# A change to a kernel

A Trainium2 kernel in Tile. Each change is traced through the code before it is run; then its result is given, and at the end why.

## The inputs

From the reference program:

~~~python
D_MODEL = 1024
BATCH = 1
SEQ = 512
DEPTH = 1
N_META = 16
HGRN_HEADS = 8
HGRN_EXPAND = 128
HGRN_FDIM = HGRN_HEADS * HGRN_EXPAND
HGRN_VDIM = D_MODEL
HGRN_HEAD_V = HGRN_VDIM // HGRN_HEADS
CONV_DIM = D_MODEL
CONV_WIDTH = 3
D_FF = 2816
FFN_CONV_WIDTH = 3
CHUNK = 64
EPS = 1e-6
IN_SIZES = (HGRN_FDIM,
            HGRN_FDIM,
            HGRN_VDIM,
            HGRN_VDIM,
            CONV_DIM,
            CONV_DIM,
            CONV_DIM,
            D_MODEL,
            D_MODEL)
IN_TOTAL = sum(IN_SIZES)
kernel_name = "hgrn2_shortconv_gated_hybrid"
_drawn_inputs = setup_inputs
def setup_inputs(seed: int = 0) -> dict:
    key = jax.random.key(seed)
    ks = jax.random.split(key, 16)
    f32 = jnp.float32
    nrm = lambda k, shape, s: jax.random.normal(k, shape, f32) * s
    return {
        "x": nrm(ks[0], (BATCH, SEQ, D_MODEL), 1.0),
        "meta_tokens": nrm(ks[1], (N_META, D_MODEL), 1.0),
        "lb_param": nrm(ks[2], (DEPTH + 1, HGRN_FDIM), 0.1),
        "attn_norm_w": 1.0 + nrm(ks[3], (DEPTH, D_MODEL), 0.02),
        "w_in": nrm(ks[4], (DEPTH, D_MODEL, IN_TOTAL), D_MODEL ** -0.5),
        "hgrn_norm_w": 1.0 + nrm(ks[5], (DEPTH, HGRN_HEAD_V), 0.02),
        "conv_w": nrm(ks[6], (DEPTH, CONV_WIDTH, CONV_DIM), CONV_WIDTH ** -0.5),
        "w_out": nrm(ks[7], (DEPTH, D_MODEL, D_MODEL), D_MODEL ** -0.5),
        "ffn_norm_w": 1.0 + nrm(ks[8], (DEPTH, D_MODEL), 0.02),
        "w_up": nrm(ks[9], (DEPTH, D_MODEL, 2 * D_FF), D_MODEL ** -0.5),
        "ffn_conv_w": nrm(ks[10], (DEPTH, FFN_CONV_WIDTH, D_FF), FFN_CONV_WIDTH ** -0.5),
        "ffn_conv_b": nrm(ks[11], (DEPTH, D_FF), 0.02),
        "w_down": nrm(ks[12], (DEPTH, D_FF, D_MODEL), D_FF ** -0.5),
        "final_norm_w": 1.0 + nrm(ks[13], (D_MODEL,), 0.02),
    }
def setup_inputs(seed=0):
    import zlib
    import numpy as np
    out = dict(_drawn_inputs(seed))
    spreads = {}
    factors = {'lb_param': 8.0,
     'attn_norm_w': 2.991,
     'hgrn_norm_w': 31.369,
     'ffn_norm_w': 15.833,
     'ffn_conv_b': 21.591,
     'final_norm_w': 7.51}
    for name, (base, spread) in spreads.items():
        noise = np.random.default_rng([zlib.crc32(name.encode()), seed]).standard_normal(out[name].shape)
        drawn = base * np.exp(spread * noise) if base else spread * noise
        out[name] = __import__('jax').numpy.asarray(drawn.astype(out[name].dtype))
    for name, factor in factors.items():
        out[name] = (out[name] * factor).astype(out[name].dtype)
    return out
~~~

## The kernel

This version passes the check below. Parts that the changes do not touch are left out, as marked.

~~~python
from contextlib import ExitStack
import concourse.bass as bass
import concourse.tile as tile
from concourse import mybir
from concourse._compat import with_exitstack
F32 = mybir.dt.float32
F32R = mybir.dt.float32r
I32 = mybir.dt.int32
AF = mybir.ActivationFunctionType
ALU = mybir.AluOpType
PSUM = bass.MemoryType.PSUM
P = 128
D = 1024
KT = D // P
NMETA = 16
SEQ = 512
L = NMETA + SEQ
T0 = 14
LT = L - T0
TC = 12
LC = L - TC
DFF = 2816
NF = DFF // P
EPS = 1e-6
NCH = SEQ // P
QW = 192
WARM = 40
# ... lines 28 to 40 stand in the diff
               ("lb0", 8), ("lb1", 8)):
    PAR[_n] = (_o, _w)
    _o += _w
NPAR = _o
@with_exitstack
def block_kernel(ctx: ExitStack, tc: tile.TileContext, xT, par, wts, pairs, ident, masks, finw, out):
# ... lines 47 to 60 stand in the diff
        next_unit[0] += 1
        raw = wpool.tile([P, KT, P], F32, name=f"wr{u}", tag="wr")
        n = KT // parts
        return raw, [lambda i=i: nc.sync.dma_start(raw[:, i:i + n, :], wts[u, :, i:i + n, :])
                     for i in range(0, KT, n)]
    def split_unit(raw, parts=1):
        h = whl.tile([P, KT, P], F32R, name="wh", tag="wh")
        lo = whl.tile([P, KT, P], F32R, name="wl", tag="wl")
        n = KT // parts
        def part(i):
            act.copy(h[:, i:i + n, :], raw[:, i:i + n, :])
            dve.tensor_tensor(lo[:, i:i + n, :], raw[:, i:i + n, :], h[:, i:i + n, :].bitcast(F32),
                              op=ALU.subtract)
        return h, lo, [lambda i=i: part(i) for i in range(0, KT, n)]
    def load_unit():
        raw, loads = fetch()
        h, lo, parts = split_unit(raw)
        loads[0]()
        parts[0]()
        return h, lo
    def mm3(ps, wh, wl, rh, rl, spans, first, last):
        at = 512 - (spans[0][1] - spans[0][0]) if len(spans) > 1 else 0
        outs = []
        for a, b in spans:
            outs.append((ps[:, at:at + b - a], a, b))
            at += b - a
        for o, a, b in outs:
            pe.matmul(o, wh, rh[:, a:b], start=first, stop=False)
            pe.matmul(o, wh, rl[:, a:b], start=False, stop=False)
        for o, a, b in outs:
            pe.matmul(o, wl, rh[:, a:b], start=False, stop=last)
    def res(ps, spans):
        n0 = spans[0][1] - spans[0][0]
        at = 512 - n0 if len(spans) > 1 else 0
        return ps[:, at:at + spans[-1][1] - spans[0][0]]
    pending = []
    beat = [0, 5]
    def tick():
        beat[0] += 1
# ... lines 100 to 106 stand in the diff
        turn[0] += 1
        return pool.tile([P, 1024], F32, name="psm", tag="psm")
    def mtile(rh, rl, spans, unit=None):
        h, lo = unit or load_unit()
        ps = new_ps()
        for k in range(KT):
            mm3(ps, h[:, k, :], lo[:, k, :], rh[k], rl[k], spans, k == 0, k == KT - 1)
            tick()
        return ps
    FULL = ((0, L // 2), (L // 2, L))
    PART = ((T0, T0 + 256), (T0 + 256, L))
    CONV = ((TC, TC + LC // 2), (TC + LC // 2, L))
    LATE = ((0, 256), (256, LT))
    def split(dst_h, dst_l, src):
        act.copy(dst_h, src)
        dve.tensor_tensor(dst_l, src, dst_h.bitcast(F32), op=ALU.subtract)
    def split_scaled(dst_h, dst_l, src, w):
        act.activation(dst_h, src, AF.Copy, scale=w)
        dve.scalar_tensor_tensor(dst_l, src, w, dst_h.bitcast(F32), op0=ALU.mult, op1=ALU.subtract)
    def evac(ps, spans, dst, r):
        dve.tensor_tensor(dst, res(ps, spans), r, op=ALU.mult)
# ... lines 128 to 145 left out
        dve.scalar_tensor_tensor(dst, t, 1.5, y, op0=ALU.add, op1=ALU.mult)
    def spread_rstd(dst, acc, bank, pool, n):
# ... lines 148 to 155 left out
        for c, o in enumerate(offs):
            dg = pool.tile([P, P], F32, name="dg", tag="dg", bufs=2)
            if c % 2:
                act.activation(dg, id_t, AF.Copy, scale=r[:, c:c + 1])
# ... lines 160 to 162 left out
                pe.matmul(bank(0)[:, o:o + P], ones, dg, start=True, stop=True)
            else:
                pe.matmul(bank(1)[:, 16:16 + n - SEQ], ones, dg[:, P - n + SEQ:], start=True, stop=True)
# ... lines 166 to 172 stand in the diff
    def load_x(k):
        nc.sync.dma_start(xt[k], xT[k * P:(k + 1) * P, :])
    nc.sync.dma_start(par_t, par)
    heads[0][1][0]()
    load_x(0)
    heads[1][1][0]()
    load_x(1)
    for i in range(1, 4):
        heads[0][1][i]()
        heads[1][1][i]()
# ... lines 183 to 194 left out
    def pr(name, i=0, n=1):
        o, _ = PAR[name]
        return par_t[:, o + i:o + i + n]
    onesD = const.tile([P, P], F32, name="onesD")
    one1 = const.tile([P, 1], F32, name="one1")
# ... lines 200 to 213 left out
    lb = const.tile([P, KT], F32, name="lb")
    lbc = const.tile([P, KT], F32, name="lbc")
    dve.tensor_tensor(lbm, pr("lb0", 0, 8), pr("lb1", 0, 8), op=ALU.max)
    dve.tensor_tensor(lbe0, pr("lb0", 0, 8), lbm, op=ALU.subtract)
    dve.tensor_tensor(lbe1, pr("lb1", 0, 8), lbm, op=ALU.subtract)
    act.activation(lbe0, lbe0, AF.Exp)
    act.activation(lbe1, lbe1, AF.Exp)
    dve.tensor_tensor(lbe1, lbe0, lbe1, op=ALU.add)
# ... lines 222 to 304 stand in the diff
        Vt = p2.tile([P, NCH, P], F32, name="Vt", tag="Vt")
        act.copy(Vt, psv)
        pm = pmisc.tile([P, 512], F32, name="pm", tag="pm")
        pe.transpose(pm[:M1, :P], V[:, :M1], id_t)
        Vm = p2.tile([M1, P], F32, name="Vm", tag="Vm")
        act.copy(Vm, pm[:M1, :P])
        yield
        G = Gs[0]
        nc.gpsimd.tensor_copy(G[:, :, :14], F[:, 1:15].unsqueeze(1).to_broadcast([P, 2, 14]))
        nc.gpsimd.tensor_copy(G[:, 1, 14:15], F[:, 15:16])
# ... lines 315 to 372 left out
        ps = pqk.tile([P, NCH, P], F32, name="psq", tag="psq")
# ... lines 374 to 422 left out
        rs = p2.tile([P, NCH + 1], F32, name="rs", tag="rs")
        rsqrt(rs, ss, P, p2, NCH + 1, "o")
        on = p2.tile([P, NCH, P], F32, name="on", tag="on", bufs=1)
        dve.tensor_tensor(on, po, rs[:, :NCH].unsqueeze(2).to_broadcast([P, NCH, P]), op=ALU.mult)
        dve.tensor_scalar(om, om, rs[:2, NCH:], None, op0=ALU.mult)
        yield
        ps = pqk.tile([P, NCH, P], F32, name="psq", tag="psq")
        for c in range(NCH):
            pe.transpose(ps[:, c, :], on[:, c, :], id_t)
        pms = pmisc.tile([P, 512], F32, name="pm", tag="pm")
# ... lines 433 to 509 stand in the diff
        fa[i] = fp2.tile([P, LT], F32, name="fa", tag="fa")
        return lambda: evac(ps, LATE, fa[i], rstd2)
    def early_val(i, unit):
        ps = mtile(vh, vl, MAIN1, unit)
        val[i] = fp2.tile([P, SEQ], F32, name="fv", tag="fv")
        return lambda: dve.tensor_tensor(val[i], ps[:, :SEQ], rstd2[:, 2:], op=ALU.mult)
    def gate(i):
        a = fa[i]
        g = fp2.tile([P, SEQ], F32, name="fg", tag="fg")
        act.activation(g, a[:, 2:], AF.Identity, bias=pr("fb", i), scale=pr("fconv", 3 * i + 2))
        for d in (1, 2):
            dve.scalar_tensor_tensor(g, a[:, 2 - d:LT - d], pr("fconv", 3 * i + 2 - d), g,
                                     op0=ALU.mult, op1=ALU.add)
        act.activation(g, g, AF.Silu)
        dve.tensor_tensor(g, g, val[i], op=ALU.mult)
        split(*gs[i], g)
    with tc.tile_pool(name="rp1", bufs=1) as rp:
        acc = fp2.tile([P, LT], F32, name="acc", tag="fa")
        for k in range(KT):
            ps = mtile(mh, ml, LATE)
            hk = xt[k][:, T0:]
            dve.tensor_tensor(hk, res(ps, LATE), hk, op=ALU.add)
            split_scaled(vh[k], vl[k], hk, pr("ffn", k))
            add_square(acc, hk, rp, LT, k)
        first = early_a(0, load_unit())
        ahead = load_unit()
# ... lines 536 to 629 stand in the diff
    for q, (f, i) in enumerate(units):
        unit = ahead
# ... lines 632 to 642 stand in the diff
    HT = [[xt[4 * q + c][:, :512] for q in range(2)] for c in range(NCH)]
    for q in range(2):
        ts = [new_ps(), new_ps()]
        for c in range(NCH):
            bank = ts[c // 2][:, c % 2 * 512:c % 2 * 512 + 512]
            for i in range(4):
# ... lines 649 to 700 stand in the diff
        nonlocal n
        if n % 2 == 0:
            wcur[:] = [w.rearrange("p k n -> p (k n)") for w in load_unit()]
# ... lines 704 to 706 left out
    def down3(o, g, c, w, first, last):
        gh, gl = (x[:, c * P:(c + 1) * P] for x in gs[g])
        wh, wl = w
        pe.matmul(o, gh, wh, start=first, stop=False)
        pe.matmul(o, gh, wl, start=False, stop=False)
        pe.matmul(o, gl, wh, start=False, stop=last)
    def down_part(grp):
        for q in range(2):
            ts = [new_ps(), new_ps()]
            banks = [ts[c // 2][:, c % 2 * 512:c % 2 * 512 + 512] for c in range(NCH)]
            for g in grp:
                w = down_block()
                for c in range(NCH):
                    down3(banks[c], g, c, w, g == grp[0], g == grp[-1])
                if g != grp[-1]:
                    yield
            for c in range(NCH):
                dve.tensor_tensor(HT[c][q], banks[c], HT[c][q], op=ALU.add)
            yield
    work = iter(())
    def more():
# ... lines 728 to 748 stand in the diff
    ss = tp.tile([P, NCH, 2], F32, name="ssf")
    junk = tp.tile([P, 512], F32, name="junkf")
    grp = spans[-1]
    ws = [[down_block() for _ in grp] for q in range(2)]
    for c in range(NCH):
        ps = new_ps()
        for q in range(2):
            o = ps[:, q * 512:(q + 1) * 512]
            for g, w in zip(grp, ws[q]):
# ... lines 758 to 772 left out
def _masks():
# ... lines 774 to 776 left out
    for lev, m in enumerate((1, 4, 16)):
        at = 0
# ... lines 779 to 784 left out
def kernel(**inputs):
    import numpy as np
    import concourse.bacc as bacc
    from concourse.bass_utils import run_bass_kernel_spmd
    a = {k: np.asarray(v) for k, v in inputs.items()}
    xT = np.ascontiguousarray(np.concatenate([a["meta_tokens"], a["x"][0]], axis=0).T)
    def cols(v, n):
        return v.reshape(n, P).T
    def taps(w, n):
        return w.reshape(3, n, P).transpose(2, 1, 0).reshape(P, 3 * n)
    par = np.ascontiguousarray(np.concatenate([
        cols(a["attn_norm_w"][0], 8), cols(a["hgrn_norm_w"][0], 1), taps(a["conv_w"][0], 8),
# ... lines 797 to 819 stand in the diff
        args.append(nc.dram_tensor(f"in_{name}", v.shape, mybir.dt.from_np(v.dtype),
                                   kind="ExternalInput").ap())
    args.append(nc.dram_tensor("out_0", (SEQ, D), F32, kind="ExternalOutput").ap())
# ... lines 823 to 826 left out
~~~

## The check

Each version is built for the chip and then run in the instruction-level simulator with its race detector on. The run must end, and the outputs must be finite and agree with the reference within bounds. A version can fail by a data race, a semaphore race, a deadlock, NaN or inf, wrong values, a read of memory that it has not written, or a refusal by the build. The simulator fills memory that was never written with NaN and refuses most reads of bytes that still belong to an earlier tile. Tile gives a tile its slot at its first write; tiles of one tag take their slots in the order in which the code first writes them, while other ready work may be reordered; a deadlock over slots is found when the kernel is built.

## Change 1, to the kernel above

~~~diff
--- before.py
+++ after.py
@@ -28,13 +28,12 @@
 GROUPS = (6, 6, 6, 4)
 G0 = EARLY = GROUPS[0]
 COLS = {"q": 0, "f": 1, "i": 2, "g": 3, "b": 4, "c": 5, "x": 6, "ga": 7, "gb": 8}
-def unit_order():
-    out = [(n, 0) for n in ("f", "q", "i")]
-    for j in range(KT):
-        if j + 1 < KT:
-            out += [(n, j + 1) for n in ("f", "q", "i")]
-        out += [(n, j) for n in ("b", "c", "x", "g", "ga", "gb")]
-    return out
+FIRST = [("f", 0), ("q", 0), ("i", 0), ("c", 0), ("x", 0), ("b", 0), ("gb", 0)]
+SINGLE = [("i", 1)] + [u for j in range(1, KT) for u in ([("i", j + 1)] if j + 1 < KT else []) + [("b", j), ("gb", j)]]
+PAIRS = [("f", "q", 1), ("g", "ga", 0)]
+for _j in range(1, KT):
+    PAIRS += ([("f", "q", _j + 1)] if _j + 1 < KT else []) + [("c", "x", _j), ("g", "ga", _j)]
+HL = L // 2
 PAR = {}
 _o = 0
 for _n, _w in (("attn", 8), ("hg", 1), ("conv", 24), ("ffn", 8), ("fconv", 66), ("fb", 22),
@@ -47,14 +46,18 @@
     nc = tc.nc
     dve, act, pe = nc.vector, nc.scalar, nc.tensor
     const = ctx.enter_context(tc.tile_pool(name="const", bufs=1))
-    xpool = ctx.enter_context(tc.tile_pool(name="xpool", bufs=1))
+    big = ctx.enter_context(tc.tile_pool(name="big", bufs=1))
     wpool = ctx.enter_context(tc.tile_pool(name="wpool", bufs=3))
     whl = ctx.enter_context(tc.tile_pool(name="whl", bufs=4))
-    pmain = ctx.enter_context(tc.tile_pool(name="pmain", bufs=2, space=PSUM))
     scan = ExitStack()
+    ppair = scan.enter_context(tc.tile_pool(name="ppair", bufs=1, space=PSUM))
     pqk = scan.enter_context(tc.tile_pool(name="pqk", bufs=2, space=PSUM))
     po_pool = scan.enter_context(tc.tile_pool(name="po", bufs=1, space=PSUM))
     pmisc = scan.enter_context(tc.tile_pool(name="pmisc", bufs=1, space=PSUM))
+    def home(i, dtype=F32, n=528, name="t"):
+        return big.tile([P, 528], dtype, name=f"{name}{i}", tag=f"b{i}")[:, :n]
+    def pbank(i):
+        return ppair.tile([P, 512], F32, name="pr", tag=f"pr{i}", bufs=1 + (i == 0))
     next_unit = [0]
     def fetch(parts=1):
         u = next_unit[0]
@@ -100,7 +103,7 @@
         if pending and beat[0] > 0 and beat[0] % beat[1] == 0:
             if next(pending[0], "end") == "end":
                 pending.pop(0)
-    mains = [pmain]
+    mains = []
     turn = [0]
     def new_ps():
         pool = mains[turn[0] // 2 % len(mains)]
@@ -166,7 +169,7 @@
         act.copy(dst[:, :SEQ], bank(0)[:, :SEQ])
         act.copy(dst[:, SEQ:], bank(1)[:, 16:16 + n - SEQ])
     par_t = const.tile([P, NPAR], F32, name="par_t")
-    xt = [xpool.tile([P, L], F32, name=f"xt{k}", tag=f"xt{k}") for k in range(KT)]
+    xt = [home(k, name="xt") for k in range(KT)]
     id_t = const.tile([P, P], F32, name="id_t")
     mk_t = const.tile([P, 3, QW], I32, name="mk_t")
     heads = [fetch(4) for _ in range(2)]
@@ -222,83 +225,184 @@
     dve.reciprocal(lbe1, lbe1)
     dve.tensor_tensor(lb, lbe0, lbe1, op=ALU.mult)
     dve.tensor_scalar(lbc, lb, -1.0, 1.0, op0=ALU.mult, op1=ALU.add)
-    mg_pool = ctx.enter_context(tc.tile_pool(name="mg", bufs=1, side="right"))
-    mh = [mg_pool.tile([P, 516], F32R, name=f"mh{k}", tag=f"mh{k}")[:, :LT] for k in range(KT)]
-    ml = [mg_pool.tile([P, 516], F32R, name=f"ml{k}", tag=f"ml{k}")[:, :LT] for k in range(KT)]
+    hp = ctx.enter_context(tc.tile_pool(name="hp", bufs=1, side="right"))
+    next_pair = [0]
+    def pair_weights():
+        w = pairs[next_pair[0]]
+        next_pair[0] += 1
+        x = wpool.tile([P, KT, P], F32, name="wr", tag="wr")
+        nc.sync.dma_start(x, w[:, 0:2].rearrange("p a (j n) -> p (a j) n", n=P))
+        t = hp.tile([P, 4 * L], F32, name="wt", tag="wt", bufs=2)[:, :4 * 512].rearrange("p (a n) -> p a n", a=4)
+        nc.sync.dma_start(t[:, 1:3, :], w[:, 1:3])
+        nc.sync.dma_start(t[:, 0, :], w[:, 2])
+        nc.sync.dma_start(t[:, 3, :], w[:, 3])
+        out = {}
+        def halves(src, names):
+            n = 4 * len(names)
+            t = "" if n == KT else "s"
+            h = whl.tile([P, n, P], F32R, name="wh", tag="wh" + t, bufs=4 if n == KT else 1)
+            lo = whl.tile([P, n, P], F32R, name="wl", tag="wl" + t, bufs=4 if n == KT else 1)
+            act.copy(h, src)
+            dve.tensor_tensor(lo, src, h.bitcast(F32), op=ALU.subtract)
+            for q, nm in enumerate(names):
+                out[nm] = (h[:, 4 * q:4 * q + 4], lo[:, 4 * q:4 * q + 4])
+        def blocks(a, b):
+            return t[:, a:b, :].rearrange("p a (j n) -> p (a j) n", n=P)
+        halves(x, ("M12", "M11"))
+        xf = x.rearrange("p (a j) n -> p a (j n)", a=2)
+        for q in (1, 2):
+            dve.tensor_tensor(t[:, q, :], t[:, q, :], t[:, 3, :], op=ALU.add)
+        dve.tensor_tensor(t[:, 3, :], t[:, 2, :], xf[:, 1, :], op=ALU.add)
+        halves(blocks(2, 4), ("S1", "S2"))
+        s4f = hp.tile([P, L], F32, name="s4", tag="ct", bufs=2)[:, :512]
+        s4 = s4f.rearrange("p (j n) -> p j n", j=4)
+        dve.tensor_tensor(s4f, t[:, 3, :], xf[:, 0, :], op=ALU.add)
+        halves(blocks(0, 2), ("M22", "S3"))
+        halves(s4, ("S4",))
+        return out
+    def product(ps, w, c, start):
+        h, lo = w
+        for j in range(4):
+            ch, cl = cmb[c, j // 2]
+            ch, cl = ch[:, j % 2], cl[:, j % 2]
+            pe.matmul(ps, h[:, j], ch, start=start and j == 0, stop=False, skip_group_check=True)
+            pe.matmul(ps, h[:, j], cl, start=False, stop=False, skip_group_check=True)
+            pe.matmul(ps, lo[:, j], ch, start=False, stop=j == 3, skip_group_check=True)
+            if j % 2:
+                tick()
+    def keep(r, n, w):
+        c = hp.tile([P, HL], F32, name=n, tag="c1" if n == "c3" else n)[:, :w]
+        act.copy(c, r)
+        return c
+    class Pair:
+        def __init__(self, w, sink, width, fill):
+            self.w, self.sink, self.width, self.fill = w, sink, width, fill
+            self.r1, self.r2, self.r3 = (pbank(q)[:, :width] for q in range(3))
+            product(self.r1, w["M11"], "U11", True)
+        def middle(self):
+            w, r1, r2, r3, n = self.w, self.r1, self.r2, self.r3, self.width
+            c1 = keep(r1, "c1", n)
+            product(r2, w["M12"], "U21", True)
+            self.sink.n1a(r2, c1)
+            product(r1, w["S2"], "D6", False)
+            self.c2 = keep(r1, "c2", n)
+            product(r3, w["S1"], "D5", True)
+            self.fill()
+            product(r1, w["S3"], "D7", False)
+            self.sink.n2b(r3, keep(r1, "c3", n))
+            self.fill()
+        def last(self):
+            product(self.r1, self.w["M22"], "D4", False)
+            self.sink.n2a(self.r1)
+            product(self.r3, self.w["S4"], "U22", False)
+            self.sink.n1b(self.r3, self.c2)
+    cmb = {}
+    def plain(c, src, jp, n):
+        for t, hl in zip(cmb[c, jp], "hl"):
+            if hl == "h":
+                act.copy(t, src)
+            else:
+                dve.tensor_tensor(t, src, cmb[c, jp][0].bitcast(F32), op=ALU.subtract)
+    def combos(hn, jp, n, total, lone):
+        A, B = slice(0, n), slice(total - n, total)
+        u11, u12 = hn[0][:, :, A], hn[0][:, :, B]
+        u21, u22 = hn[1][:, :, A], hn[1][:, :, B]
+        for c, u in [("U11", u11), ("U21", u21), ("U22", u22)] + ([("U12", u12)] if lone else []):
+            plain(c, u, jp, n)
+            yield
+        def piece():
+            return hp.tile([P, L], F32, name="ct", tag="ct", bufs=2)[:, :2 * n].rearrange("p (j n) -> p j n", j=2)
+        d5 = piece()
+        dve.tensor_tensor(d5, u11, u12, op=ALU.subtract)
+        plain("D5", d5, jp, n)
+        yield
+        d6 = piece()
+        dve.scalar_tensor_tensor(d6, d5, -1.0, u22, op0=ALU.mult, op1=ALU.subtract)
+        plain("D6", d6, jp, n)
+        yield
+        d4 = piece()
+        dve.scalar_tensor_tensor(d4, d6, -1.0, u21, op0=ALU.mult, op1=ALU.subtract)
+        plain("D4", d4, jp, n)
+        yield
+        d7 = piece()
+        dve.tensor_tensor(d7, u22, u12, op=ALU.subtract)
+        plain("D7", d7, jp, n)
+        yield
+    def normed(src, name, r, n, jp):
+        t = hp.tile([P, 4 * L], F32, name="hn", tag="wt", bufs=2)
+        hn = [t[:, h * 2 * n:(h + 1) * 2 * n].rearrange("p (j n) -> p j n", j=2) for h in range(2)]
+        for j in range(2):
+            for h in range(2):
+                k = 4 * h + 2 * jp + j
+                dve.scalar_tensor_tensor(hn[h][:, j, :], src(k), pr(name, k), r, op0=ALU.mult, op1=ALU.mult)
+        return hn
     ph = ExitStack()
     p1 = ph.enter_context(tc.tile_pool(name="ph1", bufs=1))
-    z0 = [p1.tile([P, L], F32, name=f"z0{i}") for i in range(2)]
-    uh = [p1.tile([P, L], F32R, name=f"uh{k}", tag=f"uh{k}") for k in range(KT)]
-    ul = [p1.tile([P, L], F32R, name=f"ul{k}", tag=f"ul{k}") for k in range(KT)]
+    uh = [home(8 + k, F32R, name="uh") for k in range(KT)]
+    ul = [home(16 + k, F32R, name="ul") for k in range(KT)]
     rstd = p1.tile([P, L], F32, name="rstd")
     Ks = [p1.tile([P, L + 1], F32, name=f"K{i}") for i in range(2)]
-    Vs = [p1.tile([P, L + 1], F32, name=f"V{i}") for i in range(2)]
+    V_t = p1.tile([P, L + 1], F32, name="V")
     Fs = [p1.tile([P, L + 1], F32, name=f"F{i}") for i in range(2)]
     As = [p1.tile([P, NCH, P], F32, name=f"A{i}") for i in range(2)]
-    Qs = [p1.tile([P, LT], F32, name=f"Q{i}") for i in range(2)]
-    cx = p1.tile([P, LC], F32, name="cx")
+    Qs = [p1.tile([P, L], F32, name=f"Q{i}") for i in range(2)]
+    nc.gpsimd.memset(V_t[:, L:], 0.0)
     for i in range(2):
         nc.gpsimd.memset(Ks[i][:, L:], 0.0)
-        nc.gpsimd.memset(Vs[i][:, L:], 0.0)
         nc.gpsimd.memset(Fs[i][:, L:], 1.0)
         nc.gpsimd.memset(As[i], 0.0)
+    HALF = (slice(0, HL), slice(HL, L))
+    def raw3(o, wh, wl, rh, rl, first, last):
+        pe.matmul(o, wh, rh, start=first, stop=False)
+        pe.matmul(o, wh, rl, start=False, stop=False)
+        pe.matmul(o, wl, rh, start=False, stop=last)
+    def raw_unit(unit, sink):
+        h, lo = unit
+        for i, at in enumerate(HALF):
+            o = pbank(1 - i)[:, :HL]
+            for k in range(KT):
+                raw3(o, h[:, k, :], lo[:, k, :], uh[k][:, at], ul[k][:, at], k == 0, k == KT - 1)
+                if k % 2:
+                    tick()
+            sink(o, at)
+    def half_unit(unit, i, sink):
+        h, lo = unit
+        o = pbank(1 - i)[:, :HL]
+        for k in range(KT):
+            rh, rl = cmb[(("U11", "U12"), ("U21", "U22"))[k // 4][i], k % 4 // 2]
+            raw3(o, h[:, k, :], lo[:, k, :], rh[:, k % 2], rl[:, k % 2], k == 0, k == KT - 1)
+            if k % 2:
+                tick()
+        sink(o, HALF[i])
     with tc.tile_pool(name="rp0", bufs=1) as rp:
         acc = rp.tile([P, L], F32, name="acc")
-        firsts = [(split_unit(raw, 4), new_ps()) for raw, _ in heads]
-        sides = ((FULL, L, z0[0]), (PART, LT, z0[1][:, :LT]))
+        firsts = [(split_unit(raw, 4), [pbank(i) for i in q]) for (raw, _), q in zip(heads, ((1, 2), (0, 0)))]
         for k in range(KT):
             if k % 2 == 0:
                 firsts[0][0][2][k // 2]()
             split_scaled(uh[k], ul[k], xt[k], pr("attn", k))
             if k % 2 == 0:
                 firsts[1][0][2][k // 2]()
-            for ((h, lo, _), ps), (spans, _, _) in zip(firsts, sides):
-                mm3(ps, h[:, k, :], lo[:, k, :], uh[k], ul[k], spans, k == 0, k == KT - 1)
+            for (h, lo, _), banks in firsts:
+                for o, at in zip(banks, HALF):
+                    raw3(o[:, :HL], h[:, k, :], lo[:, k, :], uh[k][:, at], ul[k][:, at], k == 0, k == KT - 1)
             if k == 5:
                 h3rd, l3rd, parts = split_unit(third[0])
                 parts[0]()
         for k in range(KT):
             add_square(acc, xt[k], rp, L, k)
-        for (_, ps), (spans, _, z) in zip(firsts, sides):
-            act.copy(z, res(ps, spans))
+        for (_, banks), dst in zip(firsts, (Fs[0], Qs[0])):
+            for o, at in zip(banks, HALF):
+                act.copy(dst[:, at], o[:, :HL])
+        ahead = [load_unit()]
         banks = [pqk.tile([P, NCH * P], F32, name="psq", tag="psq") for _ in range(2)]
         spread_rstd(rstd, acc, lambda i: banks[i], rp, L)
-        act.copy(Vs[0][:, :L], res(mtile(uh, ul, FULL, (h3rd, l3rd)), FULL))
+        raw_unit((h3rd, l3rd), lambda o, at: act.copy(V_t[:, at], o))
     p2 = ph.enter_context(tc.tile_pool(name="ph2", bufs=2))
-    def sig(src, n):
-        s = p2.tile([P, n], F32, name="sg", tag="sg")
-        act.activation(s, src, AF.Sigmoid)
-        return s
-    def fqi(j):
-        b = j % 2
-        if j:
-            ps = mtile(uh, ul, FULL)
-            z = p2.tile([P, L], F32, name="z", tag="z")
-            evac(ps, FULL, z, rstd)
-        else:
-            z = z0[0]
-            dve.tensor_tensor(z, z, rstd, op=ALU.mult)
-        s = sig(z, L)
-        dve.tensor_scalar(Fs[b][:, :L], s, lbc[:, j:j + 1], lb[:, j:j + 1], op0=ALU.mult, op1=ALU.add)
-        act.activation(Ks[b][:, :L], Fs[b][:, :L], AF.Identity, bias=one1, scale=-1.0)
-        if j:
-            ps = mtile(uh, ul, PART)
-            z = p2.tile([P, L], F32, name="z", tag="z")[:, :LT]
-            evac(ps, PART, z, rstd[:, T0:])
-        else:
-            z = z0[1][:, :LT]
-            dve.tensor_tensor(z, z, rstd[:, T0:], op=ALU.mult)
-        s = sig(z, LT)
-        dve.tensor_tensor(Qs[b], z, s, op=ALU.mult)
-        if j:
-            ps = mtile(uh, ul, FULL)
-            evac(ps, FULL, Vs[b][:, :L], rstd)
-        else:
-            dve.tensor_tensor(Vs[b][:, :L], Vs[b][:, :L], rstd, op=ALU.mult)
     M1 = NMETA + 1
     def recur(j, oS):
         b = j % 2
-        K, V, F, Q, A = Ks[b], Vs[b], Fs[b], Qs[b], As[b]
+        K, V, F, Q, A = Ks[b], V_t, Fs[b], Qs[b][:, T0:], As[b]
         psv = pqk.tile([P, NCH, P], F32, name="psq", tag="psq")
         for c in range(NCH):
             pe.transpose(psv[:, c, :], V[:, M1 + c * P:M1 + (c + 1) * P], id_t)
@@ -433,77 +537,219 @@
         pe.transpose(pms[:, :2], om, id_t[:2, :2])
         act.activation(oS[:, 2:], ps.rearrange("p a b -> p (a b)"), AF.Copy, scale=pr("hg"))
         act.activation(oS[:, :2], pms[:, :2], AF.Copy, scale=pr("hg"))
-    def mix(j, oS):
-        r = rstd[:, T0:]
-        ps = mtile(uh, ul, PART)
-        yb = p2.tile([P, LT], F32, name="yb", tag="yb")
-        evac(ps, PART, yb, r)
-        rc = rstd[:, TC:]
-        ps = mtile(uh, ul, CONV)
-        evac(ps, CONV, cx, rc)
-        ps = mtile(uh, ul, CONV)
-        z = p2.tile([P, L], F32, name="z", tag="z")[:, :LC]
-        evac(ps, CONV, z, rc)
-        dve.tensor_tensor(cx, cx, z, op=ALU.mult)
+    def ring(tag="z", bufs=3):
+        return p2.tile([P, L], F32, name=tag, tag=tag, bufs=bufs)
+    def decay(j):
+        b = j % 2
+        F, K = Fs[b][:, :L], Ks[b][:, :L]
+        act.activation(F, F, AF.Sigmoid)
+        act.activation(F, F, AF.Identity, scale=lbc[:, j:j + 1], bias=lb[:, j:j + 1])
+        act.activation(K, F, AF.Identity, bias=one1, scale=-1.0)
+    def minus(dst, r3, c3):
+        dve.scalar_tensor_tensor(dst, r3, -1.0, c3, op0=ALU.mult, op1=ALU.subtract)
+    lo_, hi_ = HALF
+    class FQ:
+        def __init__(self, j):
+            self.j, self.F, self.Q, self.s = j, Fs[j % 2], Qs[j % 2], ring()
+        def n1a(self, r2, c1):
+            dve.tensor_tensor(self.F[:, lo_], r2, c1, op=ALU.add)
+        def n2b(self, r3, c3):
+            minus(self.Q[:, hi_], r3, c3)
+            act.activation(self.s[:, hi_], self.Q[:, hi_], AF.Sigmoid)
+            dve.tensor_tensor(self.Q[:, hi_], self.Q[:, hi_], self.s[:, hi_], op=ALU.mult)
+        def n2a(self, r1):
+            act.activation(self.s[:, lo_], r1, AF.Sigmoid, scale=-1.0)
+            dve.scalar_tensor_tensor(self.Q[:, lo_], r1, -1.0, self.s[:, lo_], op0=ALU.mult, op1=ALU.mult)
+        def n1b(self, r3, c2):
+            dve.tensor_tensor(self.F[:, hi_], r3, c2, op=ALU.add)
+            decay(self.j)
+    def conv(j, cx):
         acc = p2.tile([P, LT], F32, name="cacc", tag="cacc", bufs=1)
-        dve.tensor_scalar(acc, cx[:, 2:], pr("conv", 3 * j + 2), None, op0=ALU.mult)
+        act.activation(acc, cx[:, T0:], AF.Copy, scale=pr("conv", 3 * j + 2))
         for d in (1, 2):
-            dve.scalar_tensor_tensor(acc, cx[:, 2 - d:LC - d], pr("conv", 3 * j + 2 - d), acc,
+            dve.scalar_tensor_tensor(acc, cx[:, T0 - d:L - d], pr("conv", 3 * j + 2 - d), acc,
                                      op0=ALU.mult, op1=ALU.add)
-        dve.tensor_tensor(yb, yb, acc, op=ALU.mult)
-        ps = mtile(uh, ul, PART)
-        z = p2.tile([P, L], F32, name="z", tag="z")[:, :LT]
-        evac(ps, PART, z, r)
-        s = sig(z, LT)
-        ga = p2.tile([P, LT], F32, name="gacc", tag="gacc")
-        dve.tensor_tensor(ga, z, s, op=ALU.mult)
-        ps = mtile(uh, ul, PART)
-        z = p2.tile([P, L], F32, name="z", tag="z")[:, :LT]
-        evac(ps, PART, z, r)
-        s = sig(z, LT)
-        dve.tensor_tensor(ga, ga, s, op=ALU.mult)
-        ps = mtile(uh, ul, PART)
+        return acc
+    class CX:
+        def __init__(self, j):
+            self.j, self.cx, self.x = j, ring("cx", 1), ring()
+        def n1a(self, r2, c1):
+            dve.tensor_tensor(self.cx[:, lo_], r2, c1, op=ALU.add)
+        def n2b(self, r3, c3):
+            minus(self.x[:, hi_], r3, c3)
+        def n2a(self, r1):
+            dve.scalar_tensor_tensor(self.cx[:, lo_], r1, -1.0, self.cx[:, lo_], op0=ALU.mult, op1=ALU.mult)
+        def n1b(self, r3, c2):
+            dve.tensor_tensor(self.cx[:, hi_], r3, c2, op=ALU.add)
+            dve.tensor_tensor(self.cx[:, hi_], self.cx[:, hi_], self.x[:, hi_], op=ALU.mult)
+            y[self.j] = conv(self.j, self.cx)
+    class GA:
+        def __init__(self, j):
+            self.j, self.g, self.a = j, ring("zg", 1), ring("za", 1)
+        def n1a(self, r2, c1):
+            dve.tensor_tensor(self.g[:, lo_], r2, c1, op=ALU.add)
+        def n2b(self, r3, c3):
+            minus(self.a[:, hi_], r3, c3)
+            act.activation(self.a[:, hi_], self.a[:, hi_], AF.Sigmoid)
+        def n2a(self, r1):
+            act.activation(self.a[:, lo_], r1, AF.Sigmoid, scale=-1.0)
+        def n1b(self, r3, c2):
+            g = self.g
+            dve.tensor_tensor(g[:, hi_], r3, c2, op=ALU.add)
+            s = ring()
+            act.activation(s[:, T0:], g[:, T0:], AF.Sigmoid)
+            dve.tensor_tensor(g[:, T0:], g[:, T0:], s[:, T0:], op=ALU.mult)
+            dve.tensor_tensor(g[:, T0:], g[:, T0:], self.a[:, T0:], op=ALU.mult)
+            ga[self.j] = g
+    def parts(at):
+        a = max(at.start, T0)
+        return slice(a - at.start, HL), slice(a - T0, at.stop - T0)
+    def b_gate(j):
+        def sink(o, at):
+            i, t = parts(at)
+            dve.tensor_tensor(y[j][:, t], y[j][:, t], o[:, i], op=ALU.mult)
+        return sink
+    def b_merge(j):
+        s = ring()
+        def sink(o, at):
+            i, t = parts(at)
+            act.activation(s[:, t], o[:, i], AF.Sigmoid)
+            dve.tensor_tensor(y[j][:, t], y[j][:, t], s[:, t], op=ALU.mult)
+        return sink
+    def value(j):
+        return lambda o, at: act.copy(V_t[:, at], o)
+    y, ga, merged = {}, {}, {}
+    oS = {}
+    def begin(j):
+        oS[j] = p2.tile([P, LT], F32, name="oS", tag="oS", bufs=1)
+        pending.append(recur(j, oS[j]))
+    def merge(j):
         while pending:
             if next(pending[0], "end") == "end":
                 pending.pop(0)
-        z = p2.tile([P, L], F32, name="z", tag="z")[:, :LT]
-        evac(ps, PART, z, r)
-        s = sig(z, LT)
-        dve.tensor_tensor(yb, yb, s, op=ALU.mult)
-        dve.tensor_tensor(ga, ga, oS, op=ALU.mult)
-        dve.tensor_tensor(ga, ga, yb, op=ALU.add)
-        split(mh[j], ml[j], ga)
-    fqi(0)
-    for j in range(KT):
-        oS = p2.tile([P, LT], F32, name="oS", tag="oS")
-        beat[:] = ([-10, 6] if j == 0 else [0, 7] if j + 1 < KT else [0, 5])
-        pending.append(recur(j, oS))
+        g = ga[j]
+        merged[j] = home(8 + j, n=LT, name="mg")
+        dve.tensor_tensor(g[:, T0:], g[:, T0:], oS[j], op=ALU.mult)
+        dve.tensor_tensor(merged[j], g[:, T0:], y[j], op=ALU.add)
+    def times(dst):
+        def sink(o, at):
+            dve.tensor_tensor(dst[:, at], o, rstd[:, at], op=ALU.mult)
+        return sink
+    names = ["U11", "U21", "U22", "U12"]
+    for q, c in enumerate(["U12", "U11", "U21", "U22"]):
+        for jp in range(2):
+            cmb[c, jp] = [home(24 + 4 * q + 2 * jp + h, F32R, name="cm").rearrange("p (j n) -> p j n", j=2)
+                          for h in range(2)]
+    def prepare():
+        hns = []
+        for jp in range(2):
+            hns.append(normed(lambda k: xt[k], "attn", rstd, L, jp))
+            yield
+        for q, c in enumerate(["D5", "D6", "D4", "D7"]):
+            for jp in range(2):
+                cmb[c, jp] = [home((0, 16)[jp] + 2 * q + h, F32R, name="cm").rearrange("p (j n) -> p j n", j=2)
+                              for h in range(2)]
+        works = [combos(hns[jp], jp, HL, L, True) for jp in range(2)]
+        for _ in range(4):
+            for w in works:
+                next(w)
+            yield
+        for w in works:
+            yield from w
+    work = [prepare()]
+    def some(n):
+        for _ in range(n):
+            next(work[0], None)
+    for dst in (Fs[0], Qs[0], V_t):
+        dve.tensor_tensor(dst[:, :L], dst[:, :L], rstd, op=ALU.mult)
+    decay(0)
+    s = ring()
+    act.activation(s, Qs[0], AF.Sigmoid)
+    dve.tensor_tensor(Qs[0], Qs[0], s, op=ALU.mult)
+    cx0, x0 = ring("cx", 1), ring()
+    def x_sink(o, at):
+        times(x0)(o, at)
+        dve.tensor_tensor(cx0[:, at], cx0[:, at], x0[:, at], op=ALU.mult)
+        if at is hi_:
+            y[0] = conv(0, cx0)
+    def b0_sink(o, at):
+        z = ring()
+        times(z)(o, at)
+        i, t = parts(at)
+        dve.tensor_tensor(y[0][:, t], y[0][:, t], z[:, at][:, i], op=ALU.mult)
+    def gb0_sink(o, at):
+        z = ring()
+        times(z)(o, at)
+        act.activation(z[:, at], z[:, at], AF.Sigmoid)
+        i, t = parts(at)
+        dve.tensor_tensor(y[0][:, t], y[0][:, t], z[:, at][:, i], op=ALU.mult)
+    for q, sink in enumerate((times(cx0), x_sink, b0_sink, gb0_sink)):
+        unit = ahead.pop()
+        ahead.append(load_unit())
+        some(1)
+        raw_unit(unit, sink)
+        some(1)
+        if q == 0:
+            beat[:] = [-4, 6]
+            begin(0)
+    items = [("s", value(1)), ("p", lambda: FQ(1)), ("p", lambda: GA(0)), ("m", 0)]
+    for j in range(1, KT):
         if j + 1 < KT:
-            fqi(j + 1)
-        mix(j, oS)
+            items += [("p", lambda j=j: FQ(j + 1)), ("s", value(j + 1))]
+        items += [("p", lambda j=j: CX(j)), ("p", lambda j=j: GA(j)), ("s", b_gate(j)),
+                  ("s", lambda j=j: b_merge(j)), ("m", j)]
+    cur = None
+    for q, (kind, arg) in enumerate(items):
+        if kind == "m":
+            if cur:
+                cur.last()
+                cur = None
+            merge(arg)
+            if arg + 1 < KT:
+                beat[:] = [0, 6 if arg + 2 < KT else 4]
+                begin(arg + 1)
+        elif kind == "p":
+            w = pair_weights()
+            nxt = Pair(w, arg(), HL, lambda: None)
+            if cur:
+                cur.last()
+            cur = nxt
+            some(2)
+            cur.middle()
+        else:
+            unit = ahead.pop() if ahead else load_unit()
+            sink = arg() if arg.__name__ == "<lambda>" and arg.__code__.co_argcount == 1 else arg
+            half_unit(unit, 0, sink)
+            if cur:
+                cur.last()
+                cur = None
+            some(2)
+            half_unit(unit, 1, sink)
+    some(99)
     ph.close()
     scan.close()
+    pmain = ctx.enter_context(tc.tile_pool(name="pmain", bufs=2, space=PSUM))
+    mains.append(pmain)
     pairs_ps = ExitStack()
     mains.append(pairs_ps.enter_context(tc.tile_pool(name="pmain1", bufs=2, space=PSUM)))
     HW = 258
     fp1 = ctx.enter_context(tc.tile_pool(name="fp1", bufs=1))
     fp2 = ctx.enter_context(tc.tile_pool(name="fp2", bufs=2))
     rstd2 = fp1.tile([P, LT], F32, name="rstd2")
-    ch, cl = {}, {}
-    homes = [(mg_pool, f"m{s}{k}") for s in "hl" for k in range(KT)]
-    homes += [(fp1, f"cb{i}") for i in range(12)]
+    gp0 = ctx.enter_context(tc.tile_pool(name="gp0", bufs=1))
     fa, val, gs = {}, {}, {}
-    gp0 = ctx.enter_context(tc.tile_pool(name="gp0", bufs=1))
-    slots = []
-    def more_slots(pool, n):
-        for _ in range(n):
-            i = len(slots)
-            slots.append((pool.tile([P, SEQ], F32R, name=f"gh{i}"), pool.tile([P, SEQ], F32R, name=f"gl{i}")))
-    more_slots(gp0, G0)
-    up = ExitStack()
-    vpool = up.enter_context(tc.tile_pool(name="vpool", bufs=1))
-    vh = [vpool.tile([P, LT], F32R, name=f"vh{k}", tag=f"vh{k}") for k in range(KT)]
-    vl = [vpool.tile([P, LT], F32R, name=f"vl{k}", tag=f"vl{k}") for k in range(KT)]
+    slots = [(gp0.tile([P, SEQ], F32R, name=f"gh{i}"), gp0.tile([P, SEQ], F32R, name=f"gl{i}")) for i in range(4)]
+    xt = [home(k, name="xr") for k in range(KT)]
+    for k in range(KT):
+        load_x(k)
+    mh, ml = [], []
+    for k in range(KT):
+        mh.append(home(24 + k, F32R, LT, "mh"))
+        ml.append(home(32 + k, F32R, LT, "ml"))
+        split(mh[k], ml[k], merged[k])
+    vt = [*range(16, 24), *range(8, 16)]
+    vh = [home(i, F32R, LT, "vh") for i in vt[:8]]
+    vl = [home(i, F32R, LT, "vl") for i in vt[8:]]
     MAIN1 = ((2, 2 + SEQ),)
     def early_a(i, unit):
         ps = mtile(vh, vl, LATE, unit)
@@ -536,94 +782,17 @@
         ps = new_ps()
         spread_rstd(rstd2, acc, lambda i: ps[:, 512 * i:512 * i + 512], rp, LT)
         first()
-    for c in (4, 0, 5, 1, 3, 6, 2):
-        for t in (ch, cl):
-            for jp in range(2):
-                pool, tag = homes.pop()
-                t[c, jp] = pool.tile([P, 2, HW], F32R, name=f"cmb{len(homes)}", tag=tag)
-    hp = ctx.enter_context(tc.tile_pool(name="hp", bufs=1, side="right"))
-    hn = {}
-    A, B = slice(0, HW), slice(LT - HW, LT)
-    def norm(h, j):
-        k = 4 * h + j
-        if j % 2 == 0:
-            if h == 0:
-                hn["t"] = hp.tile([P, 4 * LT], F32, name="hn", tag="wt", bufs=2)
-            hn[h, j // 2] = hn["t"][:, h * 2 * LT:(h + 1) * 2 * LT].rearrange("p (j n) -> p j n", j=2)
-        dve.scalar_tensor_tensor(hn[h, j // 2][:, j % 2, :], xt[k][:, T0:], pr("ffn", k), rstd2,
-                                 op0=ALU.mult, op1=ALU.mult)
-    def plain(c, src, sign, jp):
-        act.activation(ch[c, jp], src, AF.Copy, scale=sign)
-        if sign > 0:
-            dve.tensor_tensor(cl[c, jp], src, ch[c, jp].bitcast(F32), op=ALU.subtract)
-        else:
-            dve.scalar_tensor_tensor(cl[c, jp], src, -1.0, ch[c, jp].bitcast(F32),
-                                     op0=ALU.mult, op1=ALU.subtract)
-    def combos(jp):
-        u11, u12 = hn[0, jp][:, :, A], hn[0, jp][:, :, B]
-        u21, u22 = hn[1, jp][:, :, A], hn[1, jp][:, :, B]
-        def both(c, x, y):
-            t = hp.tile([P, 2, HW], F32, name="ct", tag="ct", bufs=2)
-            dve.tensor_tensor(t, x, y, op=ALU.subtract)
-            plain(c, t, 1.0, jp)
-            return t
-        t1 = both(4, u12, u11)
-        yield
-        plain(0, u11, -1.0, jp)
-        yield
-        t2 = both(5, u22, t1)
-        yield
-        plain(1, u21, 1.0, jp)
-        yield
-        both(3, u21, t2)
-        yield
-        both(6, u12, u22)
-        yield
-        plain(2, u22, -1.0, jp)
-        yield
-    def prepare():
+    tags = [home(i, F32R, 2 * HW, "cf") for i in range(24, 40)]
+    tags = [fp1.tile([P, 528], F32R, name=f"cb{i}")[:, :2 * HW] for i in range(12)] + tags
+    for c in ("U11", "U21", "U22", "D5", "D6", "D4", "D7"):
         for jp in range(2):
-            for j in (2 * jp, 2 * jp + 1):
-                norm(0, j)
-                norm(1, j)
-                yield
-            yield from combos(jp)
-    work = prepare()
-    def some(n):
-        for _ in range(n):
-            next(work, None)
-    def pair_weights(i):
-        w = pairs[i - EARLY]
-        x = wpool.tile([P, KT, P], F32, name="wr", tag="wr")
-        nc.sync.dma_start(x, w[:, 0:2].rearrange("p a (j n) -> p (a j) n", n=P))
-        t = hp.tile([P, 4 * LT], F32, name="wt", tag="wt", bufs=2)[:, :4 * 512].rearrange("p (a n) -> p a n", a=4)
-        nc.sync.dma_start(t[:, 1:3, :], w[:, 1:3])
-        nc.sync.dma_start(t[:, 0, :], w[:, 2])
-        nc.sync.dma_start(t[:, 3, :], w[:, 3])
-        out = {}
-        def halves(src, names):
-            n = 4 * len(names)
-            t = "" if n == KT else "s"
-            h = whl.tile([P, n, P], F32R, name="wh", tag="wh" + t, bufs=4 if n == KT else 1)
-            lo = whl.tile([P, n, P], F32R, name="wl", tag="wl" + t, bufs=4 if n == KT else 1)
-            act.copy(h, src)
-            dve.tensor_tensor(lo, src, h.bitcast(F32), op=ALU.subtract)
-            for q, nm in enumerate(names):
-                out[nm] = (h[:, 4 * q:4 * q + 4], lo[:, 4 * q:4 * q + 4])
-        def blocks(a, b):
-            return t[:, a:b, :].rearrange("p a (j n) -> p (a j) n", n=P)
-        halves(x, ("M12", "M11"))
-        xf = x.rearrange("p (a j) n -> p a (j n)", a=2)
-        for q in (1, 2):
-            dve.tensor_tensor(t[:, q, :], t[:, q, :], t[:, 3, :], op=ALU.add)
-        dve.tensor_tensor(t[:, 3, :], t[:, 2, :], xf[:, 1, :], op=ALU.add)
-        halves(blocks(2, 4), ("S1", "S2"))
-        s4f = hp.tile([P, 2 * HW], F32, name="s4", tag="ct", bufs=2)[:, :512]
-        s4 = s4f.rearrange("p (j n) -> p j n", j=4)
-        dve.tensor_tensor(s4f, t[:, 3, :], xf[:, 0, :], op=ALU.add)
-        halves(blocks(0, 2), ("M22", "S3"))
-        halves(s4, ("S4",))
-        return out
+            cmb[c, jp] = [tags.pop(0).rearrange("p (j n) -> p j n", j=2) for _ in range(2)]
+    def prepare2():
+        for jp in range(2):
+            hn = normed(lambda k: xt[k][:, T0:], "ffn", rstd2, LT, jp)
+            yield
+            yield from combos(hn, jp, HW, LT, False)
+    work[0] = prepare2()
     some(1)
     units = [(f, i) for i in range(EARLY) for f in (early_a, early_val)][1:]
     weights = None
@@ -632,11 +801,13 @@
         if q + 1 < len(units):
             ahead = load_unit()
         else:
-            weights = pair_weights(EARLY)
+            weights = pair_weights()
         end = f(i, unit)
         some(2)
         end()
         if f == early_val:
+            if len(slots) <= i:
+                slots += [tuple(home(vt[2 * q + h], F32R, SEQ, "gs") for h in range(2)) for q in range(8)]
             gs[i] = slots[i]
             gate(i)
     some(99)
@@ -649,52 +820,23 @@
                 pe.transpose(bank[:, i * P:(i + 1) * P], xt[4 * q + i][:, NMETA + c * P:NMETA + (c + 1) * P], id_t)
         for c in range(NCH):
             act.copy(HT[c][q], ts[c // 2][:, c % 2 * 512:c % 2 * 512 + 512])
-    up.close()
     pairs_ps.close()
     mains.pop()
-    ppair = pairs_ps.enter_context(tc.tile_pool(name="ppair", bufs=1, space=PSUM))
-    more_slots(ctx.enter_context(tc.tile_pool(name="gp1", bufs=1, side="right")), GROUPS[1])
-    def product(ps, w, c, start, stop):
-        h, lo = w
-        for j in range(4):
-            a = start and j == 0
-            z = j == 3
-            pe.matmul(ps, h[:, j], ch[c, j // 2][:, j % 2], start=a, stop=False, skip_group_check=True)
-            pe.matmul(ps, h[:, j], cl[c, j // 2][:, j % 2], start=False, stop=False, skip_group_check=True)
-            pe.matmul(ps, lo[:, j], ch[c, j // 2][:, j % 2], start=False, stop=z, skip_group_check=True)
-    def keep(r, n):
-        c = hp.tile([P, HW], F32, name=n, tag="c1" if n == "c3" else n)
-        act.copy(c, r)
-        return c
-    class Pair:
-        def __init__(self, i, w=None):
+    ppair = pairs_ps.enter_context(tc.tile_pool(name="ppair2", bufs=1, space=PSUM))
+    class Up:
+        def __init__(self, i):
             self.i = i
-            self.w = w or pair_weights(i)
-            self.r1, self.r2, self.r3 = (ppair.tile([P, 512], F32, name="pr", tag=f"pr{q}", bufs=1 + (q == 0))[:, :HW] for q in range(3))
-            product(self.r1, self.w["M11"], 0, True, True)
-        def middle(self):
-            i, w, r1, r2, r3 = self.i, self.w, self.r1, self.r2, self.r3
             fa[i] = fp2.tile([P, LT], F32, name="fa", tag="fa")
             val[i] = fp2.tile([P, SEQ], F32, name="fv", tag="fv")
-            c1 = keep(r1, "c1")
-            product(r2, w["M12"], 1, True, True)
-            dve.tensor_tensor(fa[i][:, :HW], r2, c1, op=ALU.subtract)
-            product(r1, w["S2"], 5, False, True)
-            self.c2 = keep(r1, "c2")
-            product(r3, w["S1"], 4, True, True)
-            more()
-            product(r1, w["S3"], 6, False, True)
-            c3 = keep(r1, "c3")
-            dve.tensor_tensor(val[i][:, 256:], r3[:, 2:], c3[:, 2:], op=ALU.add)
-            more()
-        def last(self):
-            i, w, r1, r3 = self.i, self.w, self.r1, self.r3
-            product(r1, w["M22"], 3, False, True)
-            act.copy(val[i][:, :256], r1[:, 2:])
-            product(r3, w["S4"], 2, False, True)
-            dve.scalar_tensor_tensor(fa[i][:, HW:], r3[:, 2:], -1.0, self.c2[:, 2:],
-                                     op0=ALU.mult, op1=ALU.subtract)
-            gate(i)
+        def n1a(self, r2, c1):
+            dve.tensor_tensor(fa[self.i][:, :HW], r2, c1, op=ALU.add)
+        def n2b(self, r3, c3):
+            minus(val[self.i][:, 256:], r3[:, 2:], c3[:, 2:])
+        def n2a(self, r1):
+            act.activation(val[self.i][:, :256], r1[:, 2:], AF.Copy, scale=-1.0)
+        def n1b(self, r3, c2):
+            dve.tensor_tensor(fa[self.i][:, HW:], r3[:, 2:], c2[:, 2:], op=ALU.add)
+            gate(self.i)
     n = 0
     wcur = []
     def down_block():
@@ -728,21 +870,21 @@
         next(work, None)
     starts = [sum(GROUPS[:i]) for i in range(len(GROUPS))]
     spans = [range(a, a + c) for a, c in zip(starts, GROUPS)]
-    cur = Pair(EARLY, weights)
+    cur = Pair(weights, Up(EARLY), HW, more)
     for prev, grp in zip(spans, spans[1:]):
         for i in grp:
             gs[i] = slots[i - grp[0] + (grp[0] in starts[1::2]) * G0]
         work = down_part(prev)
         for i in grp:
             cur.middle()
-            nxt = Pair(i + 1) if i + 1 < NF else None
+            nxt = Pair(pair_weights(), Up(i + 1), HW, more) if i + 1 < NF else None
             cur.last()
             cur = nxt
         for _ in work:
             pass
     pairs_ps.close()
     mains.append(ctx.enter_context(tc.tile_pool(name="pmain2", bufs=2, space=PSUM)))
-    fw = [mg_pool.tile([P, 512], F32, name=f"fw{q}", tag=f"ml{q}") for q in range(2)]
+    fw = [home(24 + q, n=512, name="fw") for q in range(2)]
     for q in range(2):
         nc.scalar.dma_start(fw[q], finw[q * 512:(q + 1) * 512].partition_broadcast(P))
     tp = ctx.enter_context(tc.tile_pool(name="tp", bufs=1, side="right"))
@@ -797,23 +939,24 @@
         cols(a["ffn_norm_w"][0], 8), taps(a["ffn_conv_w"][0], NF), cols(a["ffn_conv_b"][0], NF),
         cols(a["lb_param"][0], 8), cols(a["lb_param"][1], 8)], axis=1))
     win = a["w_in"][0].reshape(KT, P, 72, P).transpose(2, 1, 0, 3)
-    win = win[[COLS[n] * 8 + j for n, j in unit_order()]]
+    singles = win[[COLS[n] * 8 + j for n, j in FIRST + SINGLE]]
+    def halves(n1, n2):
+        n1, n2 = n1.reshape(P, 2, 512), n2.reshape(P, 2, 512)
+        return np.stack([n1[:, 1], n1[:, 0], n2[:, 1], n2[:, 0]], axis=1)
+    pairs = [halves(win[COLS[n1] * 8 + j], win[COLS[n2] * 8 + j]) for n1, n2, j in PAIRS]
     wout = a["w_out"][0].reshape(KT, P, 8, P).transpose(2, 1, 0, 3)
     wup = a["w_up"][0].reshape(KT, P, 2, NF, P).transpose(3, 2, 1, 0, 4)
     early = wup[:EARLY].reshape(2 * EARLY, P, KT, P)
-    pairs = []
-    for i in range(EARLY, NF):
-        n1, n2 = wup[i].reshape(2, P, 2, 512)
-        pairs.append(np.stack([n1[:, 1], n1[:, 0], n2[:, 1], n2[:, 0]], axis=1))
+    pairs += [halves(*wup[i]) for i in range(EARLY, NF)]
     pairs = np.ascontiguousarray(np.stack(pairs))
     wdn = a["w_down"][0].reshape(NF // 2, 2, P, 2, 512).transpose(0, 3, 2, 1, 4)
     cuts = np.cumsum(GROUPS)[:-1] // 2
     wdn = np.concatenate([g.swapaxes(0, 1).reshape(-1, P, KT, P) for g in np.split(wdn, cuts)])
-    wts = np.ascontiguousarray(np.concatenate([win, wout, early, wdn], axis=0))
+    wts = np.ascontiguousarray(np.concatenate([singles, wout, early, wdn], axis=0))
     ins = {"xT": xT, "par": par, "wts": wts, "pairs": pairs, "ident": np.eye(P, dtype=np.float32),
            "masks": _masks(),
            "finw": np.ascontiguousarray(a["final_norm_w"])}
-    nc = bacc.Bacc("TRN2", target_bir_lowering=False, num_devices=1, dynamic_dma_scratch_size=4096)
+    nc = bacc.Bacc("TRN2", target_bir_lowering=False, num_devices=1, dynamic_dma_scratch_size=1024)
     arrays, args = {}, []
     for name, v in ins.items():
         arrays[f"in_{name}"] = v
~~~

### Trace

1. Hunks in order.
- Constants: `FIRST`, `SINGLE`, `PAIRS`, `HL` = 264 replace `unit_order`.
- Pools: `big` holds one-buffer tags `b{i}` of 528 fp32 (2112 bytes). `ppair` holds tags `pr0` (two buffers), `pr1`, `pr2`. `mains` starts empty.
- `xt` moves to `b0`..`b7`.
- Helpers move up: `pair_weights`, `product`, `keep`, `Pair`, `plain`, `combos`, `normed`. `uh`/`ul` sit in `b8`..`b23`, `V_t` is single, and `raw_unit`, `half_unit` and the first products are new.
- Mixer: sinks `FQ`, `CX`, `GA`, the generator `prepare`, the `items` loop and `merge`.
- FFN: `xt` is reloaded, `mh`/`ml`/`vh`/`vl`, `cmb` and eight `gs` slots come from `b` tags, and `prepare2` and `Up` are new.
- Tail: `fw` from `b24`, `b25`. Host: new weight order, DMA scratch 1024.

2. Weight order. `FIRST` gives f0, q0, i0 to `heads` and `third`, then c0, x0, b0, gb0 to the four sinks. At q=3 the prefetch takes i1, which item 0 pops for `value(1)`. After that come i2, b1, gb1, matching the items. Singles are 7+1+6+14 = 28, and pairs carry 22×2 = 44; together 72 blocks. Pairs run FQ1, GA0, FQ2, CX1, GA1, as `PAIRS` does.

3. Signs. The old combinations were -U11, U21, -U22, u12-u11 and so on. Now `d5 = u11-u12`, `d6 = -d5-u22`, `d4 = -d6-u21`, `d7 = u22-u12`, so every one except U21 is negated. Then r1 and r3 are negated. `n1a` adds c1, `minus` gives -r3-c3, `n2a` uses scale -1, and `n1b` adds c2. Each agrees with the old subtraction or addition, so the algebra holds.

4. PSUM. In the scan, `ppair` takes 2+1+1 = 4 banks, with pqk 2, po 1 and pmisc 1: 8. The first products take `pr1`, `pr2`, `pr0`, `pr0`, which are four slots. Later `pmain` uses 4 banks and either `pmain1` or `ppair2` uses 4. A pending Pair holds r1 and r3; `half_unit(…, 0)` uses `pr1`, and half 1 follows `cur.last()`. Nothing is overcommitted.

5. Is `V_t` overwritten before `recur` reads it? For j=0, `beat[:] = [-4, 6]` just before `begin(0)` sets beat to -4. Unit q=1 gives 8 ticks (beat 4), and unit q=2 reaches 6 at its second tick, so the first segment with the `psv` and `pm` transposes is traced before `value(1)`. For j≥1, FQ(j+1) gives 10 ticks and the first segment runs at 6 or sooner, before `value(j+1)`. Any later read of V would be in left-out lines.

6. `b` tags. U tiles are 24+4q+2jp+h = 24..39. D tiles are (0,16)[jp]+2q+h, so 0..7 for jp=0 and 16..23 for jp=1. The first take over `xt`, whose last mixer read is in `normed`. The second take over `ul`, whose last read is the q=3 `raw_unit`. The question is when each D tile is written, and that is decided by how often `some` advances `prepare`.

7. Count the steps of `prepare`.
- Steps 1, 2: `normed` for jp 0 and 1.
- Steps 3 to 6: `for _ in range(4)`, both works, writing U11, U21, U22, U12.
- Steps 7 to 10: `yield from w` on works[0]: D5, D6, D4, D7 for jp=0.
- Steps 11 to 14: works[1]: D5, D6, D4, D7 for jp=1.

Each of the four sink trips calls `some(1)` twice, so 8 steps have run when the loop ends; the last is D6 for jp=0.

8. Item 0 is `("s", value(1))`. `half_unit` half 0 reads U11 and U21, both written. `some(2)` does steps 9 and 10, D4 and D7 for jp=0. Half 1 reads U12 and U22, both written. No other call advances `prepare` here; `tick` advances only `pending`.

9. Item 1 is `("p", lambda: FQ(1))`. The constructor runs `product(self.r1, w["M11"], "U11", True)`, which is fine. `cur` was None. `some(2)` does steps 11 and 12: D5 and D6 for jp=1. Then `cur.middle()` runs at once:
- `product(r2, w["M12"], "U21", True)`: written.
- `product(r1, w["S2"], "D6", False)`: jp=0 from step 8, jp=1 from step 12.
- `product(r3, w["S1"], "D5", True)`: steps 7 and 11.
- `self.fill()`: here `lambda: None`, so nothing advances.
- `product(r1, w["S3"], "D7", False)`: `for j in range(4)` takes `cmb[c, j // 2]`. For j=0,1 that is `cmb["D7", 0]`, step 10. For j=2,3 it is `cmb["D7", 1]`, which only step 14 writes, and only 12 steps have run.

So the matmuls for j=2 and j=3 read `home(22)` and `home(23)` as "cm" tiles with no earlier writer in the code.

10. Could another name fill those bytes? `cmb["D7", 1]` is created at step 3 by `home((0, 16)[jp] + 2 * q + h, …)` with q=3: tags `b22`, `b23`. Their previous owners are `ul[6]` and `ul[7]`, different tiles. Only `plain("D7", d7, jp, n)` writes the new ones, and it is traced later, so dependency tracking makes it a write after the read and cannot move it ahead. The next item, GA(0), calls `cur.last()` before its `some(2)`, so `product(self.r1, self.w["M22"], "D4", False)` also reads `cmb["D4", 1]` unwritten (step 13). The same fault appears twice.

11. Remaining places. In the FFN, `some(1)`, `some(2)` per unit and `some(99)` finish `prepare2` before `Up` pairs multiply. In the early loop at i=4, `gs[4]` takes tags of `vh[0]`, `vh[1]`, which early_a(5) and early_val(5) still read. Those matmuls do not depend on `gs[4]`, so the split can be postponed until they finish; `fa`, `fv` and `fg` have two buffers each, so no cycle is seen. Tags for `cmb` number 12+16 = 28 = 7×2×2.

12. Space: `big` 84480 bytes, weights 12288+36864, `hp` 23232, `ph1` about 21000, and the named rings about 17000. The tiles of `recur` are left out, so the total cannot be formed.

13. Weighing. The certain fault on every schedule is in step 9: FQ(1).middle() multiplies by D7 for jp=1 two generator steps before it is written. An uninitialised read is the expected report. A lack of SBUF space is only possible. The forecast is a read of memory never written.

Verdict before the run: it reads memory that it has not written, or goes out of bounds (chance of passing: 4 in 100).

### Result

The version read memory that it had not written, or went out of bounds.

~~~text
RuntimeError: Attempt to read data for sbuf tensor cm22_609 (id: 129) accessed memory that's potentially conflicting with
  - ul22_208 (line 58, id: 49)
~~~

## Trying a fix

Step 9 found this fault. The message's `cm22_609` is the tile of `home(22)`, high half of `cmb["D7", 1]`; `ul22_208`, with its line 58 and id 49, is the earlier owner of `b22`. The repair must trace generator steps 13 and 14 before `FQ(1)` calls `middle()`.

~~~diff
--- before.py
+++ after.py
@@ -715,5 +715,5 @@
                 cur.last()
             cur = nxt
-            some(2)
+            some(4)
             cur.middle()
         else:
~~~

With `some(4)`, item 1 runs generator steps 11 to 14, so D4 and D7 for jp=1 are written before `FQ(1).middle()` and its later `last()`. No tile is added, so space is unchanged. Slots also look safe: the `wt` tile of `FQ(1)` needs only the first `hn`, whose readers end at step 10, and its `ct` tile frees without these steps. The remaining risk is a later fault that this early stop hid, perhaps in left-out code. Chance of passing: 82 in 100.

The patched version passed the check.

The run confirms the count. With 8 + 2 + 4 advances, both halves of D7 are written before `middle()` and both halves of D4 before `last()`; the patched version was not run on a chip. The "must" above is too strict: step 14 had only to be traced before the D7 product inside `middle()`, and step 13 before the D4 product in `last()`. The patch cures the fault and gives up only tracing D4 and D7 for jp=1 after `FQ(1).middle()`. Later pairs run `some(4)` on a generator with no writes left, and the printed code shows no other place to mend.

## Why change 1 failed

The deciding rule is the simulator's, as stated under "The check": it refuses most reads of bytes that still belong to an earlier tile. A tile takes its slot over only at its first write, and dependency tracking keeps a write that is traced after a read behind that read, so a matmul operand's write must be traced before its first read.

Before the change these lines were safe: the mixer multiplied `uh` and `ul` directly, and `some(99)` ran the FFN's generator to its end before the first `Pair`.

A chip would be harmed, by the code: the matmuls for j=2 and j=3 would multiply by leftover bytes, likely those of `ul[6]` and `ul[7]`, and give wrong sums (not run).

The trace in hindsight. The trace's forecast was right, and by the real cause. Steps 7 to 9 decided it: 8 + 2 + 2 = 12 advances against 14 needed.

Step 1 is loose: it says "`cmb` and eight `gs` slots come from `b` tags". In the FFN, 12 of the 28 `cmb` tiles come from `fp1` as `cb{i}`; step 11 counts this correctly.

The second fault of step 10, D4 for jp=1 read by `cur.last()`, stands in the failing code but was not reached in its run; the patched version lacks it. The patched version keeps the space plan and the `gs[4]` reuse of `vh[0]` and `vh[1]`, so its pass settles the open doubts of steps 11 and 12 for the build and simulator. Steps 5 and 12 rested partly on left-out lines.

To carry over. When a generator that fills operands is advanced by counted calls between consumers, count the advances made before each read and compare them with the advance that writes the part it reads.
